# A change to a kernel

A Trainium2 kernel in Tile. Each change is traced through the code before it is run; then its result is given, and at the end why.

## The inputs

From the reference program:

~~~python
D_MODEL = 1024
BATCH = 1
SEQ = 512
DEPTH = 2
GRID_W = 64
HEAD_DIM = 64
Q_BLOCK = 128
ROPE_THETA = 10000.0
EPS = 1e-6
A_HEADS = 8
A_KV_HEADS = 2
B_HEADS = 8
B_Q_RANK = 384
B_KV_RANK = 256
B_NOPE = 64
B_ROPE = 32
B_V = 64
C_HEADS = 16
C_WIN_ROWS = 8
C_WIN_COLS = 16
D_FF = 4 * D_MODEL
A_Q = A_HEADS * HEAD_DIM
A_KV = A_KV_HEADS * HEAD_DIM
EVEN_SPLITS = (A_Q, A_Q + A_KV, A_Q + 2 * A_KV, A_Q + 2 * A_KV + B_Q_RANK,
               A_Q + 2 * A_KV + B_Q_RANK + B_KV_RANK)
EVEN_IN = A_Q + 2 * A_KV + B_Q_RANK + B_KV_RANK + B_ROPE
MIX_WIDTH = A_HEADS * HEAD_DIM + B_HEADS * B_V
C_WIDTH = C_HEADS * HEAD_DIM
N_EVEN = (DEPTH + 1) // 2
N_ODD = DEPTH // 2
kernel_name = "hybrid_gqa_mla_natten_encoder"
_drawn_inputs = setup_inputs
def setup_inputs(seed: int = 0) -> dict:
    key = jax.random.key(seed)
    ks = jax.random.split(key, 20)
    def w(k, shape, fan_in):
        return jax.random.normal(k, shape, jnp.float32) * (fan_in ** -0.5)
    def gain(k, shape):
        return 1.0 + 0.05 * jax.random.normal(k, shape, jnp.float32)
    return {
        "x": jax.random.normal(ks[0], (BATCH, SEQ, D_MODEL), jnp.float32),
        "norm_mix": gain(ks[1], (DEPTH, D_MODEL)),
        "ev_w_in": w(ks[2], (N_EVEN, D_MODEL, EVEN_IN), D_MODEL),
        "ev_a_q_norm": gain(ks[3], (N_EVEN, HEAD_DIM)),
        "ev_a_k_norm": gain(ks[4], (N_EVEN, HEAD_DIM)),
        "ev_b_q_norm": gain(ks[5], (N_EVEN, B_Q_RANK)),
        "ev_b_w_uq": w(ks[6], (N_EVEN, B_Q_RANK, B_HEADS * (B_NOPE + B_ROPE)), B_Q_RANK),
        "ev_b_kv_norm": gain(ks[7], (N_EVEN, B_KV_RANK)),
        "ev_b_w_ukv": w(ks[8], (N_EVEN, B_KV_RANK, B_HEADS * (B_NOPE + B_V)), B_KV_RANK),
        "ev_w_out": w(ks[9], (N_EVEN, MIX_WIDTH, D_MODEL), MIX_WIDTH),
        "od_w_qkv": w(ks[10], (N_ODD, D_MODEL, 3 * C_WIDTH), D_MODEL),
        "od_rpb": 0.1 * jax.random.normal(ks[11], (N_ODD, C_HEADS, 2 * C_WIN_ROWS - 1, 2 * C_WIN_COLS - 1), jnp.float32),
        "od_w_out": w(ks[12], (N_ODD, C_WIDTH, D_MODEL), C_WIDTH),
        "norm_ffn": gain(ks[13], (DEPTH, D_MODEL)),
        "ffn_w_up": w(ks[14], (DEPTH, D_MODEL, D_FF), D_MODEL),
        "ffn_w_down": w(ks[15], (DEPTH, D_FF, D_MODEL), D_FF),
        "final_norm": gain(ks[16], (D_MODEL,)),
    }
def setup_inputs(seed=0):
    import zlib
    import numpy as np
    out = dict(_drawn_inputs(seed))
    spreads = {}
    factors = {'norm_mix': 3.628,
     'ev_a_q_norm': 8.0,
     'ev_a_k_norm': 8.0,
     'ev_b_q_norm': 8.0,
     'ev_b_kv_norm': 8.0,
     'od_rpb': 7.032}
    for name, (base, spread) in spreads.items():
        noise = np.random.default_rng([zlib.crc32(name.encode()), seed]).standard_normal(out[name].shape)
        drawn = base * np.exp(spread * noise) if base else spread * noise
        out[name] = __import__('jax').numpy.asarray(drawn.astype(out[name].dtype))
    for name, factor in factors.items():
        out[name] = (out[name] * factor).astype(out[name].dtype)
    return out
~~~

## The kernel

This version passes the check below. Parts that the changes do not touch are left out, as marked.

~~~python
import math
from contextlib import ExitStack
import concourse.bass as bass
import concourse.tile as tile
from concourse import mybir
from concourse._compat import with_exitstack
F32 = mybir.dt.float32
F32R = mybir.dt.float32r
I32 = mybir.dt.int32
AF = mybir.ActivationFunctionType
ALU = mybir.AluOpType
AX = mybir.AxisListType
PSUM = bass.MemoryType.PSUM
S = 512
D = 1024
P = 128
KD = D // P
FF = 4 * D
EPS = 1e-6
NEG = -1e30
NSLOT = 30
ROWS = 8
COLS = 64
C_ID, C_I1, C_I2, C_ROPE = 0, 128, 178, 182
N_CST = C_ROPE + 4 * S
def f32(ap):
    return ap.bitcast(F32)
@with_exitstack
def encoder_kernel(ctx: ExitStack, tc: tile.TileContext, ins, out, dbg=None):
    nc = tc.nc
    PE, ACT, DVE, POOL, SP = nc.tensor, nc.scalar, nc.vector, nc.gpsimd, nc.sync
    big = ctx.enter_context(tc.tile_pool(name="big", bufs=1))
    wp = ctx.enter_context(tc.tile_pool(name="wp", bufs=3))
    scp = ctx.enter_context(tc.tile_pool(name="scp", bufs=6))
    pp = ctx.enter_context(tc.tile_pool(name="pp", bufs=4))
    tp = ctx.enter_context(tc.tile_pool(name="tp", bufs=6))
    ps = ctx.enter_context(tc.tile_pool(name="ps", bufs=1, space=PSUM))
    dr = ctx.enter_context(tc.tile_pool(name="dr", bufs=1, space=bass.MemoryType.DRAM))
    free = list(range(NSLOT))
    def take(n=1):
        assert len(free) >= n, "out of slots"
        got = [free.pop(0) for _ in range(n)]
        return got
    def give(*slots):
        free.extend(slots)
    cnt = [0]
    def nm(s):
        cnt[0] += 1
        return f"{s}_{cnt[0]}"
    class Slot:
        def __init__(self, dt=F32R):
            self.i = take()[0]
            self.t = big.tile([P, 1024], dt, tag=f"a{self.i}", name=nm("a"))
        def pair(self):
            return self.t.rearrange("p (a b) -> p a b", a=2)
        def free(self):
            give(self.i)
    def bank(tag, bufs):
        return ps.tile([P, 512], F32, tag=tag, bufs=bufs, name=nm(tag))
    def mmb():
        return bank("mm", 4)
    def sbk():
        return bank("s", 1)
    def stb():
        return bank("t", 2)
    def ob():
        return bank("o", 1)
    def scratch(dt=F32):
        return scp.tile([P, 512], dt, tag="sc", name=nm("sc"))
    def tiny(n, dt=F32):
        return tp.tile([P, n], dt, tag=f"ti{n}", name=nm("ti"))
    def keep(shape, dt, name):
        return big.tile(shape, dt, tag=name, name=name)
    cst = keep([P, C_ROPE], F32, "cst")
    ident = cst[:, C_ID : C_ID + P]
    hT = keep([P, KD, S], F32, "hT")
# ... lines 77 to 92 left out
    for half in range(2):
# ... lines 94 to 98 left out
    def gmix(l, k):
        return gT[:, 8 * l + k : 8 * l + k + 1]
    def gffn(l, k):
        return gT[:, 16 + 8 * l + k : 17 + 8 * l + k]
    def gfin(k):
        return gT[:, 32 + k : 33 + k]
# ... lines 105 to 107 left out
        DVE.tensor_scalar(yi, v.bitcast(I32), 1, None, op0=ALU.logical_shift_right)
# ... lines 109 to 111 left out
        for _ in range(3):
# ... lines 113 to 119 left out
    def chunk(parts, nk, ncol, heads=None):
        raw = wp.tile([P, 1024], F32, tag="raw", name=nm("raw"))
        r3 = raw[:, 0 : nk * ncol].rearrange("p (k n) -> p k n", k=nk)
        for lo, n, src in parts:
            SP.dma_start(r3[:, :, lo : lo + n], src)
        hi = wp.tile([P, 1024], F32R, tag="whi", name=nm("whi"))
        lo_ = wp.tile([P, 1024], F32R, tag="wlo", name=nm("wlo"))
        m = nk * ncol
        v = lambda t: t[:, 0:m].rearrange("p (k n) -> p k n", k=nk)
        if heads is None:
            ACT.activation(hi[:, 0:m], raw[:, 0:m], AF.Copy)
            DVE.tensor_tensor(lo_[:, 0:m], raw[:, 0:m], f32(hi[:, 0:m]), op=ALU.subtract)
        else:
            na, nb = heads
            hn = ncol // (na + nb)
            r4 = r3.rearrange("p k (h e) -> p k h e", h=hn)
            for e0, n, o in ((0, na, 0), (na, nb, hn * na)):
                z = [v(t)[:, :, o : o + hn * n].rearrange("p k (h e) -> p k h e", h=hn) for t in (hi, lo_)]
                src = r4[:, :, :, e0 : e0 + n]
                ACT.activation(z[0], src, AF.Copy)
                DVE.tensor_tensor(z[1], src, f32(z[0]), op=ALU.subtract)
        return v(hi), v(lo_)
    def rows(w, k0, nk):
        return w[k0 * P : (k0 + nk) * P, :].rearrange("(k p) n -> p k n", p=P)
    flip = [0]
    def group(alt):
        flip[0] ^= 1
        if alt and flip[0]:
            return [sbk(), stb(), stb(), ob()]
        return [mmb() for _ in range(4)]
    def dense(w, xk, col0, ncols, evac, kstep=2, k0=0, alt=False):
        mt = [(o, min(P, ncols - o)) for o in range(0, ncols, P)]
        banks = group(alt) if len(mt) == 4 else [mmb() for _ in mt]
        nk = len(xk)
        for kk in range(0, nk, kstep):
            n = min(kstep, nk - kk)
            hi, lo = chunk([(0, ncols, rows(w, k0 + kk, n)[:, :, col0 : col0 + ncols])], n, ncols)
            for k in range(n):
                x = xk[kk + k]
                for b, (o, m) in zip(banks, mt):
                    mm3(b[0:m, :], hi[:, k, o : o + m], lo[:, k, o : o + m], x[:, 0, :], x[:, 1, :],
                        kk + k == 0, kk + k == nk - 1)
        for j, (b, (o, m)) in enumerate(zip(banks, mt)):
            evac(j, b[0:m, :])
    def mm3(o, wh, wl, xh, xl, first, last):
        PE.matmul(o, wh, xh, start=first, stop=False)
        PE.matmul(o, wh, xl, start=False, stop=False)
        PE.matmul(o, wl, xh, start=False, stop=last)
    def split_g(src, g, dst):
        ACT.activation(dst[:, 0, :], src, AF.Copy, scale=g)
        DVE.scalar_tensor_tensor(dst[:, 1, :], src, g, f32(dst[:, 0, :]), op0=ALU.mult, op1=ALU.subtract)
    def natural(ap):
        return ap.rearrange("p (c r) -> p r c", r=ROWS)
    def sumsq_acc(k, acc, nat=False):
        sq = acc if k == 0 else scratch()
        if nat:
            ACT.activation(sq.rearrange("p (r c) -> p r c", r=ROWS), natural(hT[:, k, :]), AF.Square)
        else:
            ACT.activation(sq, hT[:, k, :], AF.Square)
        if k:
            POOL.tensor_tensor(acc, acc, sq, op=ALU.add)
    def compact_r(acc):
        b = stb()
        for i in range(4):
            PE.matmul(b[:, i : i + 1], acc[:, i * P : (i + 1) * P], ones[:, 0:1], start=True, stop=True)
        v = tiny(4)
        DVE.tensor_scalar(v, b[:, 0:4], 1.0 / D, EPS, op0=ALU.mult, op1=ALU.add)
        return rsqrt(v, 4)
    def bcast_cols(col_ap, nparts, bk):
        for i in range(4):
            PE.transpose(bk[0:nparts, i * P : (i + 1) * P], col_ap(i), ident)
    X = [Slot() for _ in range(KD)]
# ... lines 192 to 204 left out
    for s_ in xq:
# ... lines 206 to 210 left out
    rpA, rpB = Slot(F32), Slot(F32)
    for j, s_ in enumerate((rpA, rpB)):
        SP.dma_start(s_.t, ins["cst"][:, C_ROPE + 2 * S * j : C_ROPE + 2 * S * (j + 1)])
    (cosA, sinA), (cosB, sinB) = ((s_.t[:, 0:S], s_.t[:, S:]) for s_ in (rpA, rpB))
    XP = [s_.pair() for s_ in X]
    w_in = ins["ev_w_in"][0]
    sw16 = [q ^ 16 for q in range(32)]
    sw8 = [q ^ 8 for q in range(32)]
    def rope(src, cos, sin, mask, n=P):
        sh = scratch()
        DVE.stream_shuffle(sh[0:n, :], src[0:n, :], mask)
        c = scratch()
        POOL.tensor_tensor(c[0:n, :], src[0:n, :], cos[0:n, :], op=ALU.mult)
        DVE.tensor_tensor(sh[0:n, :], sh[0:n, :], sin[0:n, :], op=ALU.mult)
        DVE.tensor_tensor(c[0:n, :], c[0:n, :], sh[0:n, :], op=ALU.add)
        return c
    def stats_to_tok(bk, n, name):
        st = scratch()
        ACT.activation(st[0:n, :], bk[0:n, :], AF.Copy)
        tb = stb()
        for i in range(4):
            PE.transpose(tb[:, i * n : (i + 1) * n], st[0:n, i * P : (i + 1) * P], ident[0:n, 0:n])
        v = keep([P, 4 * n], F32, name)
        v3 = v.rearrange("p (i n) -> p i n", i=4)
        DVE.tensor_tensor(v3, tb[:, 0 : 4 * n].rearrange("p (i n) -> p i n", i=4),
                          r0sq.unsqueeze(2).to_broadcast([P, 4, n]), op=ALU.mult)
        DVE.tensor_scalar(v, v, 1.0, EPS, op0=ALU.mult, op1=ALU.add)
        y = rsqrt(v, 4 * n)
        DVE.tensor_tensor(v3, y.rearrange("p (i n) -> p i n", i=4),
                          r0.unsqueeze(2).to_broadcast([P, 4, n]), op=ALU.mult)
        return v3
    QA = [Slot() for _ in range(4)]
    st1 = ob()
    def stat(src, idx, total, lhs, bk, n):
        sq = scratch()
        ACT.activation(sq, src, AF.Square)
        PE.matmul(bk[0:n, :], lhs, sq, start=idx == 0, stop=idx == total - 1)
    def ind1(t):
        return cst[:, C_I1 + 10 * t : C_I1 + 10 * t + 10]
    def ind2(t):
        return cst[:, C_I2 + 2 * t : C_I2 + 2 * t + 2]
    def ev_q(t, b):
        stat(b, t, 5, ind1(t), st1, 10)
        qg = scratch()
        ACT.activation(qg, b, AF.Copy, scale=gT[:, 45:46])
        rt = rope(qg, cosA, sinA, sw16)
        q = QA[t].pair()
        for e in range(2):
            a, z = 64 * e, 64 * (1 - e)
            ACT.activation(q[a : a + 64, e, :], rt[a : a + 64, :], AF.Copy)
            DVE.tensor_tensor(q[z : z + 64, e, :], rt[a : a + 64, :], f32(q[a : a + 64, e, :]), op=ALU.subtract)
    dense(w_in, XP, 0, 512, ev_q)
    r0 = keep([P, 4], F32, "r0")
    r0sq = keep([P, 4], F32, "r0sq")
    DVE.tensor_copy(r0, compact_r(acc))
    DVE.tensor_tensor(r0sq, r0, r0, op=ALU.mult)
    KA = [Slot() for _ in range(2)]
    VA = Slot()
    VAv = VA.t.rearrange("p (i v e) -> p i v e", i=4, v=2)
    cqS = [Slot() for _ in range(3)]
    ckS = [Slot() for _ in range(2)]
    hold = {}
    def ev_ka(b):
        stat(b, 4, 5, ind1(4), st1, 10)
        kg = scratch()
        ACT.activation(kg, b, AF.Copy, scale=gT[:, 46:47])
# ... lines 277 to 281 left out
        bk = stb()
# ... lines 283 to 287 left out
        DVE.tensor_tensor(kn, krot, bk, op=ALU.mult)
# ... lines 289 to 294 left out
    def ev_va(b):
        vs = scratch()
        ACT.activation(vs, b, AF.Copy)
        tb = stb()
        for i in range(4):
            PE.transpose(tb[:, i * P : (i + 1) * P], vs[:, i * P : (i + 1) * P], ident)
        for i in range(4):
            src = tb[:, i * P : (i + 1) * P].rearrange("p (v e) -> p v e", v=2)
            ACT.activation(VAv[:, i, :, 0:64], src, AF.Copy, scale=r0[:, i : i + 1])
            DVE.scalar_tensor_tensor(VAv[:, i, :, 64:128], src, r0[:, i : i + 1], f32(VAv[:, i, :, 0:64]),
                                     op0=ALU.mult, op1=ALU.subtract)
    def ev_cq(t, b):
        stat2(t, b)
        split_g(b, gT[:, 40 + t : 41 + t], cqS[t].pair())
    def ev_ckv(t, b):
        stat2(3 + t, b)
        split_g(b, gT[:, 43 + t : 44 + t], ckS[t].pair())
    sqs = {}
    def stat2(t, b):
# ... lines 314 to 320 left out
        if t in (2, 4):
            if t == 2:
                sqs["bk"] = stb()
            PE.matmul(sqs["bk"][0:2, :], ind2(0 if t == 2 else 1), sq.t[:, 0:512], start=t == 2, stop=t == 4)
            sq.free()
    def ev_g1(j, b):
        if j == 0:
            ev_ka(b)
        elif j == 1:
            ev_va(b)
        else:
            ev_cq(j - 2, b)
    dense(w_in, XP, 512, 512, ev_g1)
    rpA.free()
    PTS = {}
    def attn_head(passes, scale, V, vlhs, pair_tile, odd):
        o = ob()
        for half in range(2):
            pth, ptl = Slot(), Slot()
            h3 = pth.t.rearrange("p (k q) -> p k q", k=4)
            l3 = ptl.t.rearrange("p (k q) -> p k q", k=4)
            for u in range(2):
                i = 2 * half + u
                s = sbk()
                pl = passes(i)
                for n, (lh, rh) in enumerate(pl):
                    PE.matmul(s, lh, rh, start=n == 0, stop=n == len(pl) - 1)
                t = tiny(4)
                p = pp.tile([P, 512], F32, tag="p", name=nm("p"))
                DVE.tensor_tensor_reduce(p, s, zeros.to_broadcast([P, S]), op0=ALU.add, op1=ALU.min, scale=scale(i),
                                         scalar=3e38, accum_out=t[:, 1:2])
                ACT.activation(p, p, AF.Exp, bias=t[:, 1:2], scale=-1.0, accum_out=t[:, 2:3])
                DVE.reciprocal(t[:, 3:4], t[:, 2:3])
                POOL.tensor_scalar(p, p, t[:, 3:4], 1.0, op0=ALU.mult, op1=ALU.mult)
                tb = stb()
                for k in range(4):
                    PE.transpose(tb[:, k * P : (k + 1) * P], p[:, k * P : (k + 1) * P], ident)
                t3 = tb.rearrange("p (k q) -> p k q", k=4)
                ACT.activation(h3[:, :, u * P : (u + 1) * P], t3, AF.Copy)
                DVE.tensor_tensor(l3[:, :, u * P : (u + 1) * P], t3, f32(h3[:, :, u * P : (u + 1) * P]),
                                  op=ALU.subtract)
            for k in range(4):
                for n, m3 in enumerate((h3, l3)):
                    PE.matmul(o[:, 256 * half : 256 * half + 256], vlhs(k), m3[:, k, :],
                              start=k == 0 and n == 0, stop=k == 3 and n == 1, skip_group_check=True)
            pth.free()
            ptl.free()
        fold_o(o, pair_tile, odd)
    def fold_o(o, pair_tile, odd):
        c = scratch()
        ACT.activation(c[0:64, :], o[64:128, :], AF.Copy)
        a = 64 * odd
        DVE.tensor_tensor(pair_tile[a : a + 64, :], o[0:64, :], c[0:64, :], op=ALU.add)
    def split(src, dst):
        ACT.activation(dst[:, 0, :], src, AF.Copy)
        DVE.tensor_tensor(dst[:, 1, :], src, f32(dst[:, 0, :]), op=ALU.subtract)
    O = []
    scA = hold["scA"]
    for t in range(4):
        pt = scratch()
        for e in range(2):
            h = 2 * t + e
            kv = h // 4
            q, k = QA[t].pair(), KA[kv].pair()
            attn_head(
                lambda i, q=q, k=k, e=e: [(q[:, e, i * P : (i + 1) * P], k[:, 0, :]),
                                          (q[:, e, i * P : (i + 1) * P], k[:, 1, :])],
                lambda i, h=h: scA[:, i, h : h + 1],
                VA, lambda kt, kv=kv: VAv[:, kt, kv, :], pt, e)
        QA[t].free()
        if t == 1:
            KA[0].free()
        if t == 3:
            KA[1].free()
            VA.free()
        os_ = Slot()
        split(pt, os_.pair())
        O.append(os_)
    kst = Slot()
    def ev_g2(j, b):
        if j == 0:
            ev_cq(2, b)
        elif j < 3:
            ev_ckv(j - 1, b)
        else:
            kc = scratch()
            ACT.activation(kc[0:32, :], b[0:32, :], AF.Copy)
            kr = rope(kc, cosB, sinB, sw8, 32)
            bk = stb()
            bcast_cols(lambda i: r0[:, i : i + 1].to_broadcast([P, 32]), 32, bk)
            DVE.tensor_tensor(kr[0:32, :], kr[0:32, :], bk[0:32, :], op=ALU.mult)
            kp = kst.pair()
            ACT.activation(kp[0:32, 0, :], kr[0:32, :], AF.Copy)
            DVE.tensor_tensor(kp[0:32, 1, :], kr[0:32, :], f32(kp[0:32, 0, :]), op=ALU.subtract)
    dense(w_in, XP, 1024, 416, ev_g2)
    for s_ in X:
        s_.free()
    sB = stats_to_tok(sqs["bk"], 2, "rsB")
    scB = keep([P, 4], F32, "scB")
    DVE.tensor_scalar(scB, sB[:, :, 0], -(96.0 ** -0.5), 1.0, op0=ALU.mult, op1=ALU.mult)
    bk = stb()
    bcast_cols(lambda i: sB[:, i, 1:2].to_broadcast([P, P]), P, bk)
    skvb = Slot(F32)
    ACT.activation(skvb.t[:, 0:512], bk, AF.Copy)
    w_uq, w_ukv = ins["ev_b_w_uq"][0], ins["ev_b_w_ukv"][0]
    CQ, CK = [s_.pair() for s_ in cqS], [s_.pair() for s_ in ckS]
    def projB(g):
        Q = [Slot() for _ in range(4)]
        K = [Slot() for _ in range(4)]
        V = [Slot() for _ in range(2)]
        ch = [chunk([(0, 384, rows(w_uq, 0, 2)[:, :, 384 * g : 384 * g + 384])], 2, 384, (64, 32)),
              chunk([(0, 384, rows(w_uq, 2, 1)[:, :, 384 * g : 384 * g + 384])], 1, 384, (64, 32))]
        banks = [mmb() for _ in range(3)]
        for k in range(3):
            hi, lo = (z[:, k % 2, :] for z in ch[k // 2])
            for m, b in enumerate(banks):
                sl = slice(m * P, (m + 1) * P)
                mm3(b, hi[:, sl], lo[:, sl], CQ[k][:, 0, :], CQ[k][:, 1, :], k == 0, k == 2)
        b = banks[2]
        qc = scratch()
        ACT.activation(qc, b, AF.Copy)
        qr = rope(qc, cosB, sinB, sw8)
        stg = Slot()
        split(qr, stg.pair())
        for j in range(4):
            SP.dma_start(f32(Q[j].pair()[64:96, :, :]), f32(stg.pair()[32 * j : 32 * j + 32, :, :]))
            SP.dma_start(f32(K[j].pair()[64:96, :, :]), f32(kst.pair()[0:32, :, :]))
        stg.free()
        for j in range(4):
            b, a = banks[j // 2], 64 * (j % 2)
            q = Q[j].pair()
            ACT.activation(q[0:64, 0, :], b[a : a + 64, :], AF.Copy)
            DVE.tensor_tensor(q[0:64, 1, :], b[a : a + 64, :], f32(q[0:64, 0, :]), op=ALU.subtract)
        hi, lo = chunk([(0, 512, rows(w_ukv, 0, 2)[:, :, 512 * g : 512 * g + 512])], 2, 512, (64, 64))
        banks = [mmb() for _ in range(2)]
        for k in range(2):
            for m, b in enumerate(banks):
                sl = slice(m * P, (m + 1) * P)
                mm3(b, hi[:, k, sl], lo[:, k, sl], CK[k][:, 0, :], CK[k][:, 1, :], k == 0, k == 1)
        for m in range(2):
            kn = scratch()
            DVE.tensor_tensor(kn, banks[m], skvb.t[:, 0:512], op=ALU.mult)
            for e in range(2):
                kp = K[2 * m + e].pair()
                ACT.activation(kp[0:64, 0, :], kn[64 * e : 64 * e + 64, :], AF.Copy)
                if e == 0:
                    DVE.tensor_tensor(kp[0:64, 1, :], kn[0:64, :], f32(kp[0:64, 0, :]), op=ALU.subtract)
                else:
                    hi_t = scratch(F32R)
                    ACT.activation(hi_t[64:128, :], kn[64:128, :], AF.Copy)
                    DVE.tensor_tensor(kp[0:64, 1, :], kn[64:128, :], f32(hi_t[64:128, :]), op=ALU.subtract)
        for ip in range(2):
            b = mmb()
            v = V[ip].t.rearrange("p (i h e) -> p i h e", i=2, h=4)
            for ii in range(2):
                i = 2 * ip + ii
                for k in range(2):
                    ts = slice(i * P, (i + 1) * P)
                    o = b[:, 256 * ii : 256 * ii + 256]
                    wh, wl = hi[:, k, 256:512], lo[:, k, 256:512]
                    PE.matmul(o, CK[k][:, 0, ts], wh, start=k == 0, stop=False, skip_group_check=True)
                    PE.matmul(o, CK[k][:, 0, ts], wl, start=False, stop=False, skip_group_check=True)
                    PE.matmul(o, CK[k][:, 1, ts], wh, start=False, stop=k == 1, skip_group_check=True)
                src = b[:, 256 * ii : 256 * ii + 256].rearrange("p (h e) -> p h e", h=4)
                ACT.activation(v[:, ii, :, 0:64], src, AF.Copy, scale=sB[:, i, 1:2])
                DVE.scalar_tensor_tensor(v[:, ii, :, 64:128], src, sB[:, i, 1:2], f32(v[:, ii, :, 0:64]),
                                         op0=ALU.mult, op1=ALU.subtract)
        return Q, K, V
    def attnB(g, QKV):
        Q, K, V = QKV
        vv = [s_.t.rearrange("p (i h e) -> p i h e", i=2, h=4) for s_ in V]
        for t in range(2):
            pt = scratch()
            for e in range(2):
                j = 2 * t + e
                q, k = Q[j].pair(), K[j].pair()
                def passes(i, q=q, k=k):
                    ts = slice(i * P, (i + 1) * P)
                    return [(q[0:96, 0, ts], k[0:96, 0, :]), (q[0:96, 1, ts], k[0:96, 0, :]),
                            (q[0:96, 0, ts], k[0:96, 1, :])]
                attn_head(passes, lambda i: scB[:, i : i + 1], V,
                          lambda kt, j=j: vv[kt // 2][:, kt % 2, j, :], pt, e)
                Q[j].free()
                K[j].free()
            os_ = Slot()
            split(pt, os_.pair())
            O.append(os_)
        for s_ in V:
            s_.free()
    def out_proj(w, k0, n):
        ok = [O[k].pair() for k in range(k0, k0 + n)]
        for c in range(2):
            def ev(j, b, c=c):
                m = 4 * c + j
                DVE.tensor_tensor(hT[:, m, :], hT[:, m, :], b, op=ALU.add)
            dense(w, ok, 512 * c, 512, ev, k0=k0)
    qkv = projB(0)
    attnB(0, qkv)
    qkv = projB(1)
    for s_ in cqS + ckS + [kst, skvb, rpB]:
        s_.free()
    attnB(1, qkv)
    w_out = ins["ev_w_out"][0]
    out_proj(w_out, 0, 6)
    out_proj(w_out, 6, 2)
    for s_ in O:
        s_.free()
    O.clear()
    def mlp(l, after=None):
        X = [Slot() for _ in range(KD)]
        acc = keep([P, S], F32, "acc")
        for k in range(KD):
            split_g(hT[:, k, :], gffn(l, k), X[k].pair())
            sumsq_acc(k, acc)
        xp = [s_.pair() for s_ in X]
        r2b = keep([P, S], F32, "rb")
        for stage in range(2):
            U = [Slot() for _ in range(16)]
            for c in range(4):
                def ev(j, b, c=c):
                    u = U[4 * c + j].pair()
                    t = scratch()
                    ACT.activation(t, b, AF.Relu)
                    uu = scratch()
                    POOL.tensor_tensor(uu, t, t, op=ALU.mult)
                    ACT.activation(u[:, 0, :], uu, AF.Copy)
                    DVE.tensor_tensor(u[:, 1, :], uu, f32(u[:, 0, :]), op=ALU.subtract)
                dense(ins["ffn_w_up"][l], xp, 2048 * stage + 512 * c, 512, ev, alt=True)
            if stage == 0:
                b = stb()
                PE.matmul(b, ones, acc, start=True, stop=True)
                v = scratch()
                DVE.tensor_scalar(v, b, 1.0 / D, EPS, op0=ALU.mult, op1=ALU.add)
                DVE.reciprocal(r2b, v)
            else:
                for s_ in X:
                    s_.free()
            up = [s_.pair() for s_ in U]
            for c in range(2):
                def ev(j, b, c=c):
                    m = 4 * c + j
                    t = scratch()
                    DVE.tensor_tensor(t, b, r2b, op=ALU.mult)
                    DVE.tensor_tensor(hT[:, m, :], hT[:, m, :], t, op=ALU.add)
                    if stage == 1 and after:
                        after(m)
                dense(ins["ffn_w_down"][l], up, 512 * c, 512, ev, k0=16 * stage, alt=True)
            for s_ in U:
                s_.free()
    mlp(0)
    bx = dr.tile([16, 2, P, 256], F32, name="bx")
    R = Slot(F32)
    Fi = Slot(F32)
    Fe = Slot(F32)
    rpb = ins["od_rpb"][0]
    for qr in range(8):
        SP.dma_start(R.t[16 * qr : 16 * qr + 16, 0:248],
# ... lines 578 to 592 left out
    X = [Slot() for _ in range(KD)]
# ... lines 594 to 597 left out
    XP = [s_.pair() for s_ in X]
    w_qkv = ins["od_w_qkv"][0]
    def rows_r1():
        r1 = keep([P, 4], F32, "r1")
        DVE.tensor_copy(r1, compact_r(acc))
        bk = stb()
        bcast_cols(lambda i: r1[:, i : i + 1].to_broadcast([P, P]), P, bk)
        rb = keep([P, S], F32, "rb")
        ACT.activation(rb, bk, AF.Copy)
        hold["r1"], hold["rb"] = r1, rb
    def projC(g):
        Q = [Slot() for _ in range(2)]
        QE = [scp.tile([P, 2, P], F32R, tag="qe", bufs=4, name=nm("qe")) for _ in range(2)]
        K = [Slot() for _ in range(4)]
        V = [Slot() for _ in range(2)]
        banks = [mmb() for _ in range(4)]
        for kk in range(0, KD, 2):
            src = rows(w_qkv, kk, 2)
            hi, lo = chunk([(0, 256, src[:, :, 256 * g : 256 * g + 256]),
                            (256, 256, src[:, :, D + 256 * g : D + 256 * g + 256])], 2, 512)
            for k in range(2):
                x = XP[kk + k]
                for m, b in enumerate(banks):
                    mm3(b, hi[:, k, m * P : (m + 1) * P], lo[:, k, m * P : (m + 1) * P], x[:, 0, :], x[:, 1, :],
                        kk + k == 0, kk + k == KD - 1)
        if g == 0:
            rows_r1()
        r1, rb = hold["r1"], hold["rb"]
        for t in range(2):
            qn = scratch()
            DVE.scalar_tensor_tensor(qn, banks[t], 0.125, rb, op0=ALU.mult, op1=ALU.mult)
            kn = scratch()
            DVE.tensor_tensor(kn, banks[2 + t], rb, op=ALU.mult)
            q = Q[t].pair()
            for e in range(2):
                a, z = 64 * e, 64 * (1 - e)
                ACT.activation(q[a : a + 64, e, :], qn[a : a + 64, :], AF.Copy)
                DVE.tensor_tensor(q[z : z + 64, e, :], qn[a : a + 64, :], f32(q[a : a + 64, e, :]), op=ALU.subtract)
                kt = K[2 * t + e].pair()
                ACT.activation(kt[a : a + 64, 0, :], kn[a : a + 64, :], AF.Copy)
                DVE.tensor_tensor(kt[a : a + 64, 1, :], kn[a : a + 64, :], f32(kt[a : a + 64, 0, :]), op=ALU.subtract)
                SP.dma_start(f32(kt[z : z + 64, :, :]), f32(kt[a : a + 64, :, :]))
                for z in range(2):
                    SP.dma_start(f32(QE[t][:, e, 64 * z : 64 * z + 64]), f32(q[:, e, 448 - 448 * z : 512 - 448 * z]))
        banks = [mmb() for _ in range(2)]
        for kk in range(0, KD, 4):
            hi, lo = chunk([(0, 256, rows(w_qkv, kk, 4)[:, :, 2 * D + 256 * g : 2 * D + 256 * g + 256])], 4, 256)
            for k in range(4):
                x = XP[kk + k]
                first, last = kk + k == 0, kk + k == KD - 1
                for i in range(4):
                    o = banks[i // 2][:, 256 * (i % 2) : 256 * (i % 2) + 256]
                    ts = slice(i * P, (i + 1) * P)
                    PE.matmul(o, x[:, 0, ts], hi[:, k, :], start=first and i % 2 == 0, stop=False, skip_group_check=True)
                    PE.matmul(o, x[:, 0, ts], lo[:, k, :], start=False, stop=False, skip_group_check=True)
                    PE.matmul(o, x[:, 1, ts], hi[:, k, :], start=False, stop=last, skip_group_check=True)
        for i in range(4):
            v = V[i // 2].t.rearrange("p (i h e) -> p i h e", i=2, h=4)[:, i % 2]
            src = banks[i // 2][:, 256 * (i % 2) : 256 * (i % 2) + 256].rearrange("p (h e) -> p h e", h=4)
            ACT.activation(v[:, :, 0:64], src, AF.Copy, scale=r1[:, i : i + 1])
            DVE.scalar_tensor_tensor(v[:, :, 64:128], src, r1[:, i : i + 1], f32(v[:, :, 0:64]),
                                     op0=ALU.mult, op1=ALU.subtract)
        return Q, QE, K, V
    def attnC(g, QKV):
        Q, QE, K, V = QKV
        vv = [s_.t.rearrange("p (i h e) -> p i h e", i=2, h=4) for s_ in V]
        for t in range(2):
            pt = scratch()
            for e in range(2):
                j = 2 * t + e
                hd = 4 * g + j
                bias = scp.tile([P, 2, 256], F32, tag="bias", bufs=2, name=nm("bias"))
                SP.dma_start(bias, bx[hd].rearrange("t q k -> q t k"))
                q, k = Q[t].pair(), K[j].pair()
                pth, ptl = Slot(), Slot()
                sb, pe, T1, T2 = None, None, None, None
                for n_, u in enumerate((3, 0, 1, 2)):
                    if n_ % 2 == 0:
# ... lines 676 to 683 left out
                    for n in range(2):
                        PE.matmul(s, lh, rh[n], start=n == 0, stop=n == 1, skip_group_check=True)
                    tt = tiny(4)
                    pt2 = pp.tile([P, 512], F32, tag="p", name=nm("p"))
                    sp, p = pt2[:, 0:256], pt2[:, 256:512]
                    DVE.tensor_tensor_reduce(sp, s, bias[:, 0 if u < 3 else 1, :], op0=ALU.add, op1=ALU.min,
                                             scale=-1.0, scalar=3e38, accum_out=tt[:, 0:1])
                    ACT.activation(p, sp, AF.Exp, bias=tt[:, 0:1], scale=-1.0, accum_out=tt[:, 1:2])
                    DVE.reciprocal(tt[:, 2:3], tt[:, 1:2])
                    POOL.tensor_scalar(p, p, tt[:, 2:3], 1.0, op0=ALU.mult, op1=ALU.mult)
                    if u == 3:
                        pe = p
                        T1 = stb()
                        PE.transpose(T1[:, 0:128], p[:, 0:128], ident)
                    elif u == 0:
                        PE.transpose(T1[:, 128:256], p[:, 0:128], ident)
                        PE.transpose(T1[:, 256:384], p[:, 128:256], ident)
                    elif u == 1:
                        PE.transpose(T1[:, 384:512], p[:, 0:128], ident)
                        ACT.activation(pth.t[:, 448:896], T1[:, 64:512], AF.Copy)
                        DVE.tensor_tensor(ptl.t[:, 448:896], T1[:, 64:512], f32(pth.t[:, 448:896]), op=ALU.subtract)
                        T2 = stb()
# ... lines 706 to 721 left out
                ptl.free()
                fold_o(o, pt, e)
                K[j].free()
            Q[t].free()
            os_ = Slot()
            split(pt, os_.pair())
            O.append(os_)
        for s_ in V:
            s_.free()
    for g in range(4):
        qkv = projC(g)
        if g == 3:
            for s_ in X:
                s_.free()
        attnC(g, qkv)
    out_proj(ins["od_w_out"][0], 0, 6)
    out_proj(ins["od_w_out"][0], 6, 2)
    for s_ in O:
        s_.free()
    O.clear()
    def after(m):
        if m == 0:
            hold["acc"] = keep([P, S], F32, "acc")
        sumsq_acc(m, hold["acc"], True)
    mlp(1, after)
    Y = [Slot(F32) for _ in range(4)]
    G = [Slot(F32) for _ in range(4)]
# ... lines 749 to 770 left out
        half = d // 2
# ... lines 772 to 792 left out
_INS = ["x", "norm_mix", "ev_w_in", "ev_a_q_norm", "ev_a_k_norm", "ev_b_q_norm", "ev_b_w_uq", "ev_b_kv_norm",
        "ev_b_w_ukv", "ev_w_out", "od_w_qkv", "od_rpb", "od_w_out", "norm_ffn", "ffn_w_up", "ffn_w_down",
        "final_norm"]
def kernel(**inputs):
# ... lines 797 to 801 left out
    for name in _INS + ["cst"]:
        a = np.ascontiguousarray(inputs[name] if name != "cst" else constants())
        arrays[f"in_{name}_dram"] = a
        aps[name] = nc.dram_tensor(f"in_{name}_dram", a.shape, mybir.dt.from_np(a.dtype), kind="ExternalInput").ap()
    out = nc.dram_tensor("out_0_dram", (1, S, D), F32, kind="ExternalOutput").ap()
# ... lines 807 to 811 left out
~~~

## The check

Each version is built for the chip and then run in the instruction-level simulator with its race detector on. The run must end, and the outputs must be finite and agree with the reference within bounds. A version can fail by a data race, a semaphore race, a deadlock, NaN or inf, wrong values, a read of memory that it has not written, or a refusal by the build. The simulator fills memory that was never written with NaN and refuses most reads of bytes that still belong to an earlier tile. Tile gives a tile its slot at its first write; tiles of one tag take their slots in the order in which the code first writes them, while other ready work may be reordered; a deadlock over slots is found when the kernel is built. The race detector takes semaphore waits and drains, with what follows from them, as order. Queue order serves between TensorE's matmuls and transposes, except in the row-tile case below; on another engine it does not order a compute instruction's write after an earlier compute instruction's read, whatever the distance. It also counts as data races, when nothing orders them, two engines on one PSUM bank and 32-partition quadrant, reads included; two matmuls from different row tiles of one tiling mode into one bank and quadrant; and two Pool instructions in which different Q7 cores both read or both write the same 16 partitions, the cores being counted from each operand's start partition. A wait on an engine's compute instruction covers its earlier compute instructions. Most reads of SBUF or PSUM bytes last written under another tensor's name are refused, padding included.

## Change 1, to the kernel above

~~~diff
--- before.py
+++ after.py
@@ -141,6 +141,23 @@
         return v(hi), v(lo_)
     def rows(w, k0, nk):
         return w[k0 * P : (k0 + nk) * P, :].rearrange("(k p) n -> p k n", p=P)
+    def run(gen):
+        for _ in gen:
+            pass
+    def chain(*gens):
+        for g in gens:
+            yield from g
+    def weave(main, steps, fill, start=0.0, done=1.0):
+        n, got, fl = 0, 0, list_len(fill)
+        for _ in main:
+            n += 1
+            want = fl[1] * min(1.0, max(0.0, (n / steps - start) / (done - start)))
+            while got < want and next(fl[0], None) is not None:
+                got += 1
+        for _ in fl[0]:
+            pass
+    def list_len(fill):
+        return (iter(fill[0]), fill[1])
     flip = [0]
     def group(alt):
         flip[0] ^= 1
@@ -159,8 +176,11 @@
                 for b, (o, m) in zip(banks, mt):
                     mm3(b[0:m, :], hi[:, k, o : o + m], lo[:, k, o : o + m], x[:, 0, :], x[:, 1, :],
                         kk + k == 0, kk + k == nk - 1)
+            if kk + n < nk:
+                yield 1
         for j, (b, (o, m)) in enumerate(zip(banks, mt)):
             evac(j, b[0:m, :])
+        yield 1
     def mm3(o, wh, wl, xh, xl, first, last):
         PE.matmul(o, wh, xh, start=first, stop=False)
         PE.matmul(o, wh, xl, start=False, stop=False)
@@ -259,7 +279,7 @@
             a, z = 64 * e, 64 * (1 - e)
             ACT.activation(q[a : a + 64, e, :], rt[a : a + 64, :], AF.Copy)
             DVE.tensor_tensor(q[z : z + 64, e, :], rt[a : a + 64, :], f32(q[a : a + 64, e, :]), op=ALU.subtract)
-    dense(w_in, XP, 0, 512, ev_q)
+    run(dense(w_in, XP, 0, 512, ev_q))
     r0 = keep([P, 4], F32, "r0")
     r0sq = keep([P, 4], F32, "r0sq")
     DVE.tensor_copy(r0, compact_r(acc))
@@ -330,10 +350,10 @@
             ev_va(b)
         else:
             ev_cq(j - 2, b)
-    dense(w_in, XP, 512, 512, ev_g1)
+    run(dense(w_in, XP, 512, 512, ev_g1))
     rpA.free()
     PTS = {}
-    def attn_head(passes, scale, V, vlhs, pair_tile, odd):
+    def attn_head(passes, scale, vlhs, pair_tile, odd):
         o = ob()
         for half in range(2):
             pth, ptl = Slot(), Slot()
@@ -359,13 +379,18 @@
                 ACT.activation(h3[:, :, u * P : (u + 1) * P], t3, AF.Copy)
                 DVE.tensor_tensor(l3[:, :, u * P : (u + 1) * P], t3, f32(h3[:, :, u * P : (u + 1) * P]),
                                   op=ALU.subtract)
+                if u == 0:
+                    yield 1
             for k in range(4):
                 for n, m3 in enumerate((h3, l3)):
                     PE.matmul(o[:, 256 * half : 256 * half + 256], vlhs(k), m3[:, k, :],
                               start=k == 0 and n == 0, stop=k == 3 and n == 1, skip_group_check=True)
             pth.free()
             ptl.free()
+            if half == 0:
+                yield 1
         fold_o(o, pair_tile, odd)
+        yield 1
     def fold_o(o, pair_tile, odd):
         c = scratch()
         ACT.activation(c[0:64, :], o[64:128, :], AF.Copy)
@@ -376,26 +401,25 @@
         DVE.tensor_tensor(dst[:, 1, :], src, f32(dst[:, 0, :]), op=ALU.subtract)
     O = []
     scA = hold["scA"]
-    for t in range(4):
-        pt = scratch()
-        for e in range(2):
-            h = 2 * t + e
-            kv = h // 4
-            q, k = QA[t].pair(), KA[kv].pair()
-            attn_head(
-                lambda i, q=q, k=k, e=e: [(q[:, e, i * P : (i + 1) * P], k[:, 0, :]),
-                                          (q[:, e, i * P : (i + 1) * P], k[:, 1, :])],
-                lambda i, h=h: scA[:, i, h : h + 1],
-                VA, lambda kt, kv=kv: VAv[:, kt, kv, :], pt, e)
-        QA[t].free()
-        if t == 1:
-            KA[0].free()
-        if t == 3:
-            KA[1].free()
-            VA.free()
-        os_ = Slot()
-        split(pt, os_.pair())
-        O.append(os_)
+    def attnA():
+        for t in range(4):
+            pt = scratch()
+            for e in range(2):
+                h = 2 * t + e
+                kv = h // 4
+                q, k = QA[t].pair(), KA[kv].pair()
+                yield from attn_head(
+                    lambda i, q=q, k=k, e=e: [(q[:, e, i * P : (i + 1) * P], k[:, z, :]) for z in range(2)],
+                    lambda i, h=h: scA[:, i, h : h + 1], lambda kt, kv=kv: VAv[:, kt, kv, :], pt, e)
+            QA[t].free()
+            if t == 1:
+                KA[0].free()
+            if t == 3:
+                KA[1].free()
+                VA.free()
+            os_ = Slot()
+            split(pt, os_.pair())
+            O.append(os_)
     kst = Slot()
     def ev_g2(j, b):
         if j == 0:
@@ -412,19 +436,23 @@
             kp = kst.pair()
             ACT.activation(kp[0:32, 0, :], kr[0:32, :], AF.Copy)
             DVE.tensor_tensor(kp[0:32, 1, :], kr[0:32, :], f32(kp[0:32, 0, :]), op=ALU.subtract)
-    dense(w_in, XP, 1024, 416, ev_g2)
-    for s_ in X:
-        s_.free()
-    sB = stats_to_tok(sqs["bk"], 2, "rsB")
-    scB = keep([P, 4], F32, "scB")
-    DVE.tensor_scalar(scB, sB[:, :, 0], -(96.0 ** -0.5), 1.0, op0=ALU.mult, op1=ALU.mult)
-    bk = stb()
-    bcast_cols(lambda i: sB[:, i, 1:2].to_broadcast([P, P]), P, bk)
-    skvb = Slot(F32)
-    ACT.activation(skvb.t[:, 0:512], bk, AF.Copy)
+    def prepB():
+        yield from dense(w_in, XP, 1024, 416, ev_g2)
+        for s_ in X:
+            s_.free()
+        sB = stats_to_tok(sqs["bk"], 2, "rsB")
+        scB = keep([P, 4], F32, "scB")
+        DVE.tensor_scalar(scB, sB[:, :, 0], -(96.0 ** -0.5), 1.0, op0=ALU.mult, op1=ALU.mult)
+        bk = stb()
+        bcast_cols(lambda i: sB[:, i, 1:2].to_broadcast([P, P]), P, bk)
+        skvb = Slot(F32)
+        ACT.activation(skvb.t[:, 0:512], bk, AF.Copy)
+        hold["sB"], hold["scB"], hold["skvb"] = sB, scB, skvb
+        yield 1
     w_uq, w_ukv = ins["ev_b_w_uq"][0], ins["ev_b_w_ukv"][0]
     CQ, CK = [s_.pair() for s_ in cqS], [s_.pair() for s_ in ckS]
-    def projB(g):
+    def projB(g, res):
+        sB, skvb = hold["sB"], hold["skvb"]
         Q = [Slot() for _ in range(4)]
         K = [Slot() for _ in range(4)]
         V = [Slot() for _ in range(2)]
@@ -436,6 +464,7 @@
             for m, b in enumerate(banks):
                 sl = slice(m * P, (m + 1) * P)
                 mm3(b, hi[:, sl], lo[:, sl], CQ[k][:, 0, :], CQ[k][:, 1, :], k == 0, k == 2)
+        yield 1
         b = banks[2]
         qc = scratch()
         ACT.activation(qc, b, AF.Copy)
@@ -451,12 +480,14 @@
             q = Q[j].pair()
             ACT.activation(q[0:64, 0, :], b[a : a + 64, :], AF.Copy)
             DVE.tensor_tensor(q[0:64, 1, :], b[a : a + 64, :], f32(q[0:64, 0, :]), op=ALU.subtract)
+        yield 1
         hi, lo = chunk([(0, 512, rows(w_ukv, 0, 2)[:, :, 512 * g : 512 * g + 512])], 2, 512, (64, 64))
         banks = [mmb() for _ in range(2)]
         for k in range(2):
             for m, b in enumerate(banks):
                 sl = slice(m * P, (m + 1) * P)
                 mm3(b, hi[:, k, sl], lo[:, k, sl], CK[k][:, 0, :], CK[k][:, 1, :], k == 0, k == 1)
+        yield 1
         for m in range(2):
             kn = scratch()
             DVE.tensor_tensor(kn, banks[m], skvb.t[:, 0:512], op=ALU.mult)
@@ -469,6 +500,7 @@
                     hi_t = scratch(F32R)
                     ACT.activation(hi_t[64:128, :], kn[64:128, :], AF.Copy)
                     DVE.tensor_tensor(kp[0:64, 1, :], kn[64:128, :], f32(hi_t[64:128, :]), op=ALU.subtract)
+        yield 1
         for ip in range(2):
             b = mmb()
             v = V[ip].t.rearrange("p (i h e) -> p i h e", i=2, h=4)
@@ -485,8 +517,9 @@
                 ACT.activation(v[:, ii, :, 0:64], src, AF.Copy, scale=sB[:, i, 1:2])
                 DVE.scalar_tensor_tensor(v[:, ii, :, 64:128], src, sB[:, i, 1:2], f32(v[:, ii, :, 0:64]),
                                          op0=ALU.mult, op1=ALU.subtract)
-        return Q, K, V
-    def attnB(g, QKV):
+        res.extend((Q, K, V))
+        yield 1
+    def attnB(QKV):
         Q, K, V = QKV
         vv = [s_.t.rearrange("p (i h e) -> p i h e", i=2, h=4) for s_ in V]
         for t in range(2):
@@ -498,7 +531,7 @@
                     ts = slice(i * P, (i + 1) * P)
                     return [(q[0:96, 0, ts], k[0:96, 0, :]), (q[0:96, 1, ts], k[0:96, 0, :]),
                             (q[0:96, 0, ts], k[0:96, 1, :])]
-                attn_head(passes, lambda i: scB[:, i : i + 1], V,
+                yield from attn_head(passes, lambda i: hold["scB"][:, i : i + 1],
                           lambda kt, j=j: vv[kt // 2][:, kt % 2, j, :], pt, e)
                 Q[j].free()
                 K[j].free()
@@ -507,22 +540,22 @@
             O.append(os_)
         for s_ in V:
             s_.free()
-    def out_proj(w, k0, n):
-        ok = [O[k].pair() for k in range(k0, k0 + n)]
-        for c in range(2):
-            def ev(j, b, c=c):
-                m = 4 * c + j
-                DVE.tensor_tensor(hT[:, m, :], hT[:, m, :], b, op=ALU.add)
-            dense(w, ok, 512 * c, 512, ev, k0=k0)
-    qkv = projB(0)
-    attnB(0, qkv)
-    qkv = projB(1)
-    for s_ in cqS + ckS + [kst, skvb, rpB]:
-        s_.free()
-    attnB(1, qkv)
+    def out_proj(w, c, k0, n):
+        def ev(j, b):
+            m = 4 * c + j
+            DVE.tensor_tensor(hT[:, m, :], hT[:, m, :], b, op=ALU.add)
+        yield from dense(w, [O[k].pair() for k in range(k0, k0 + n)], 512 * c, 512, ev, k0=k0)
     w_out = ins["ev_w_out"][0]
-    out_proj(w_out, 0, 6)
-    out_proj(w_out, 6, 2)
+    B0, B1 = [], []
+    def freeB():
+        for s_ in cqS + ckS + [kst, hold["skvb"], rpB]:
+            s_.free()
+        return iter(())
+    weave(attnA(), 32, (chain(prepB(), projB(0, B0)), 10))
+    weave(attnB(B0), 16, (chain(projB(1, B1), freeB(), out_proj(w_out, 0, 0, 4)), 7))
+    weave(attnB(B1), 16, (out_proj(w_out, 1, 0, 6), 3))
+    run(out_proj(w_out, 0, 4, 4))
+    run(out_proj(w_out, 1, 6, 2))
     for s_ in O:
         s_.free()
     O.clear()
@@ -545,7 +578,7 @@
                     POOL.tensor_tensor(uu, t, t, op=ALU.mult)
                     ACT.activation(u[:, 0, :], uu, AF.Copy)
                     DVE.tensor_tensor(u[:, 1, :], uu, f32(u[:, 0, :]), op=ALU.subtract)
-                dense(ins["ffn_w_up"][l], xp, 2048 * stage + 512 * c, 512, ev, alt=True)
+                run(dense(ins["ffn_w_up"][l], xp, 2048 * stage + 512 * c, 512, ev, alt=True))
             if stage == 0:
                 b = stb()
                 PE.matmul(b, ones, acc, start=True, stop=True)
@@ -564,7 +597,7 @@
                     DVE.tensor_tensor(hT[:, m, :], hT[:, m, :], t, op=ALU.add)
                     if stage == 1 and after:
                         after(m)
-                dense(ins["ffn_w_down"][l], up, 512 * c, 512, ev, k0=16 * stage, alt=True)
+                run(dense(ins["ffn_w_down"][l], up, 512 * c, 512, ev, k0=16 * stage, alt=True))
             for s_ in U:
                 s_.free()
     mlp(0)
@@ -605,7 +638,7 @@
         rb = keep([P, S], F32, "rb")
         ACT.activation(rb, bk, AF.Copy)
         hold["r1"], hold["rb"] = r1, rb
-    def projC(g):
+    def projC(g, res):
         Q = [Slot() for _ in range(2)]
         QE = [scp.tile([P, 2, P], F32R, tag="qe", bufs=4, name=nm("qe")) for _ in range(2)]
         K = [Slot() for _ in range(4)]
@@ -620,6 +653,7 @@
                 for m, b in enumerate(banks):
                     mm3(b, hi[:, k, m * P : (m + 1) * P], lo[:, k, m * P : (m + 1) * P], x[:, 0, :], x[:, 1, :],
                         kk + k == 0, kk + k == KD - 1)
+            yield 1
         if g == 0:
             rows_r1()
         r1, rb = hold["r1"], hold["rb"]
@@ -639,6 +673,7 @@
                 SP.dma_start(f32(kt[z : z + 64, :, :]), f32(kt[a : a + 64, :, :]))
                 for z in range(2):
                     SP.dma_start(f32(QE[t][:, e, 64 * z : 64 * z + 64]), f32(q[:, e, 448 - 448 * z : 512 - 448 * z]))
+        yield 1
         banks = [mmb() for _ in range(2)]
         for kk in range(0, KD, 4):
             hi, lo = chunk([(0, 256, rows(w_qkv, kk, 4)[:, :, 2 * D + 256 * g : 2 * D + 256 * g + 256])], 4, 256)
@@ -651,13 +686,16 @@
                     PE.matmul(o, x[:, 0, ts], hi[:, k, :], start=first and i % 2 == 0, stop=False, skip_group_check=True)
                     PE.matmul(o, x[:, 0, ts], lo[:, k, :], start=False, stop=False, skip_group_check=True)
                     PE.matmul(o, x[:, 1, ts], hi[:, k, :], start=False, stop=last, skip_group_check=True)
+            if kk == 0:
+                yield 1
         for i in range(4):
             v = V[i // 2].t.rearrange("p (i h e) -> p i h e", i=2, h=4)[:, i % 2]
             src = banks[i // 2][:, 256 * (i % 2) : 256 * (i % 2) + 256].rearrange("p (h e) -> p h e", h=4)
             ACT.activation(v[:, :, 0:64], src, AF.Copy, scale=r1[:, i : i + 1])
             DVE.scalar_tensor_tensor(v[:, :, 64:128], src, r1[:, i : i + 1], f32(v[:, :, 0:64]),
                                      op0=ALU.mult, op1=ALU.subtract)
-        return Q, QE, K, V
+        res.extend((Q, QE, K, V))
+        yield 1
     def attnC(g, QKV):
         Q, QE, K, V = QKV
         vv = [s_.t.rearrange("p (i h e) -> p i h e", i=2, h=4) for s_ in V]
@@ -691,6 +729,7 @@
                     ACT.activation(p, sp, AF.Exp, bias=tt[:, 0:1], scale=-1.0, accum_out=tt[:, 1:2])
                     DVE.reciprocal(tt[:, 2:3], tt[:, 1:2])
                     POOL.tensor_scalar(p, p, tt[:, 2:3], 1.0, op0=ALU.mult, op1=ALU.mult)
+                    yield 1
                     if u == 3:
                         pe = p
                         T1 = stb()
@@ -728,14 +767,17 @@
             O.append(os_)
         for s_ in V:
             s_.free()
-    for g in range(4):
-        qkv = projC(g)
-        if g == 3:
-            for s_ in X:
-                s_.free()
-        attnC(g, qkv)
-    out_proj(ins["od_w_out"][0], 0, 6)
-    out_proj(ins["od_w_out"][0], 6, 2)
+    w_out1 = ins["od_w_out"][0]
+    sets = [[] for _ in range(4)]
+    run(projC(0, sets[0]))
+    for g in range(3):
+        weave(attnC(g, sets[g]), 16, (projC(g + 1, sets[g + 1]), 7))
+    for s_ in X:
+        s_.free()
+    weave(attnC(3, sets[3]), 16, (out_proj(w_out1, 0, 0, 6), 3))
+    run(out_proj(w_out1, 1, 0, 6))
+    run(out_proj(w_out1, 0, 6, 2))
+    run(out_proj(w_out1, 1, 6, 2))
     for s_ in O:
         s_.free()
     O.clear()
~~~

### Trace

1. The hunks in diff order.
- `run`, `chain`, `weave`, `list_len` are added: Python-time interleaving of generators.
- `dense` yields after each weight chunk but the last, and once after evacuation.
- `attn_head` loses `V` and yields four times a head; it uses slots `pth`/`ptl` and tags `s`, `t`, `o`, `p`.
- `attnA`, `prepB`, `projB`, `attnB`, `out_proj` become generators. `sB`, `scB`, `skvb` go through `hold`.
- `freeB` gives back eight slots: `cqS` (3), `ckS` (2), `kst`, `skvb`, `rpB`.
- Three weaves replace the sequence, and the out projection is split by `c` and `k0`.
- The MLP wraps `dense` in `run`.
- `projC` and `attnC` yield, and four sets are woven.

2. Yield counts. `attn_head`: `u == 0` twice, `half == 0` once, the end once, so 4; `attnA` gives 32 and `attnB` 16. `prepB`: dense with nk=8, kstep 2 gives 3+1, plus 1, so 5. `projB` gives 5. Weave 1's fill is 10, as stated. `out_proj` with n=4 gives 2, so weave 2's fill is 7. With n=6 it gives 3. The constants agree.

3. Is `hold` written before it is read? `projB` reads `hold["sB"]` at its first `next`, which `chain` makes after `prepB` is exhausted. `attnB(B0)` unpacks at its first `next`, after weave 1 has drained its fill and `res.extend` has run. Closed.

4. Out of slots in weave 1? At its start these are held: X 8, rpB 1, QA 4, KA 2, VA 1, cqS 3, ckS 2, kst 1, which is 22, plus probably one `sq` slot of `stat2` (body partly left out). `projB` takes 10 when 10·n/32 > 5, so at n=17. By then X is free, as are QA[0], QA[1] and KA[0]. Held: rpB 1, QA 2, KA 1, VA 1, cqS 3, ckS 2, kst 1, skvb 1, O 2, pth/ptl 2 = 16. There are 14 free, so taking 10 works. `stg` at n=20 finds space. Closed.

5. State after weave 1. Held: rpB 1, cqS 3, ckS 2, kst 1, skvb 1, O 4, B0's ten = 22. Eight are free.

6. When does `freeB` run? The text is `chain(projB(1, B1), freeB(), out_proj(w_out, 0, 0, 4))`. `projB` and `out_proj` contain `yield`, so calling them runs nothing. `freeB` has no `yield`; it loops over `s_.free()` and ends with `return iter(())`. Python evaluates it while building the arguments, before the weave takes its first step. The eight slots are therefore given back before `projB(1)` has issued anything. The list is first-in first-out: eight truly free slots, then cqS0, cqS1, cqS2, ckS0, ckS1, kst, skvb, rpB.

7. Does anyone take those slots before their last reader? By hand for weave 2:
- To n=1: head 0, half 0 takes two true slots for `pth`, `ptl`. Then want = 7/16 > 0, so `projB(1)` starts and takes ten: Q0-3, K0, K1 from the six true slots left, then K2=cqS0, K3=cqS1, V0=cqS2, V1=ckS0.
- n=2: half 0 ends and gives its two back at the tail; want 0.875, no fill.
- To n=3: half 1 takes `pth`=ckS1 and `ptl`=kst, and the writes through `h3`, `l3` are issued for u=0. Then want 1.31 > 1, so fill step 2: `stg = Slot()` takes skvb.
The old tiles are still to be read: CK[0], CK[1] in fill steps 3 and 5, kst in the step-2 DMAs, skvb in step 4.

8. Are K2, K3, V0 harmful? Their first writes come in step 2 or later, and all CQ reads of `projB(1)` lie in step 1. These reuses follow the last reader, so they close.

9. V1 on ckS0's tag, bufs=1. In `for ip in range(2)` at ip=1, ii=0 does matmuls into `b[:, 0:256]`, and then `ACT.activation(v[:, ii, :, 0:64], src, ...)` is V1's first write. It needs the slot, which old ckS0 releases only after all its accessors. Those include the ii=1 matmuls that read `CK[0][:, 0, ts]` and `CK[0][:, 1, ts]`, which come later. Can they be moved ahead? They write `b[:, 256:512]`, the same tile and 2 KiB bank that the ii=0 ACT and DVE instructions read. The Trainium skill's PSUM page calls ACT or DVE against a PE write in one bank and quadrant a collision even at different columns, and dependencies by bank keep the matmuls after those reads. So the ACT copy waits for the slot, the slot for the ii=1 matmuls, and the matmuls for the ACT copy. That is a cycle.

10. Does `pth` on ckS1 add another? Its first write waits for CK[1]'s last reader, the same ii=1 matmuls of ip=1, which are already in the cycle. Head 0's `o` and `fold_o` hang behind it, so the main stream stops too. `stg` on skvb waits for both `kn` reads of `skvb.t`. Those scratches come after `fold_o`'s `c` in tag `sc`, whose tiles are first written in code order, and `c` waits for `pth`. This is a second tie.

11. Could this be a stale read instead? The new tile does not receive the address while the old one still has accessors, so the old bytes are not overwritten; the allocation stalls. There is no data race either, because Tile orders the slot through its release.

12. Does the result depend on hidden lines? By n=3, fifteen slots have been requested against eight true ones plus two returned. A small miscount would move which tile meets which, but premature slots would still be handed out. The sets printed in step 5 fix the total unless a hidden line keeps a slot.

13. Remaining places. O coverage: c=0 takes k 0-3 and 4-7, c=1 takes 0-5 and 6-7; complete, and O[4], O[5] exist before weave 3. `attnC` yields 16 and `projC` 7, both matching. Slots at g=2, n=1: X 8, set 8, O 4, pth/ptl 2, new set 8 = 30, exactly NSLOT. `qe` has four buffers for two sets. The inner lines of `attnC` are left out and not judged. `out_proj` is a generator everywhere it is used.

14. Weighing. The first fault is the eager `freeB()`: V1 takes the slot of `ckS[0]` while later matmuls in the same bank still read it. It follows from Python evaluation order and the slot count, on every schedule. The forecast is that the build finds a slot deadlock in the second weave.

Verdict before the run: it deadlocks (chance of passing: 4 in 100).

### Result

The version deadlocked.

~~~text
DeadlockException: Deadlock detected!
Tile a_408_1813 (needed by I-1830, InstActivation from kernel.py::379) is waiting for a slot of tag 'a26' of pool 'big' (bufs=1); all of that tag's slots are held by a_87_433.
Tile a_417_1840 (needed by I-1841, InstActivation from kernel.py::400) is waiting for a slot of tag 'a2' of pool 'big' (bufs=1); all of that tag's slots are held by a_234_1122.
Tile t_429_1900 (needed by I-1901, InstMatmult from kernel.py::377) is waiting for a slot of tag 't' of pool 'ps' (bufs=2); all of that tag's slots are held by t_413_1825, t_421_1869.
Tile a_394_1741 (needed by I-2090, InstActivation from kernel.py::517) is waiting for a slot of tag 'a25' of pool 'big' (bufs=1); all of that tag's slots are held by a_86_432.
Tile s_463_2041 (needed by I-2042, InstMatmult from kernel.py::367) is waiting for a slot of tag 's' of pool 'ps' (bufs=1); all of that tag's slots are held by s_459_2024.
Tile p_461_2029 (needed by I-2030, InstCustomDveAnt from kernel.py::370) is waiting for a slot of tag 'p' of pool 'pp' (bufs=4); all of that tag's slots are held by p_428_1895, p_437_1934, p_443_1961, p_451_1994.
Tile whi_588_2629 (needed by I-2631, InstActivation from kernel.py::130) is waiting for a slot of tag 'whi' of pool 'wp' (bufs=3); all of that tag's slots are held by whi_431_1909, whi_526_2337, whi_555_2484.
Tile mm_522_2332 (needed by I-2344, InstMatmult from kernel.py::185) is waiting for a slot of tag 'mm' of pool 'ps' (bufs=4); all of that tag's slots are held by mm_433_1915, mm_434_1916, mm_468_2083, mm_521_2331.
Tile raw_632_2856 (needed by I-2857, InstDMACopy from kernel.py::124) is waiting for a slot of tag 'raw' of pool 'wp' (bufs=3); all of that tag's slots are held by raw_587_2627, raw_622_2788, raw_625_2818.
If the tiles on a line above must be live at the same time, raise bufs= for their tag or give some of them another tag.
  line 849, in kernel: with tile.TileContext(nc) as tc:
~~~

## Trying a fix

Trace steps 6, 7 and 9 found it: eager `freeB()`. V1, a_394, waits on 'a25' held by ckS0, a_86; 'a26' and 'a2' match `pth` on ckS1 and `stg` on skvb. A lazy `freeB` also needs a later fill: 24 held plus ten exceeds 30 at n=1.

~~~diff
--- before.py
+++ after.py
@@ -551,7 +551,7 @@
         for s_ in cqS + ckS + [kst, hold["skvb"], rpB]:
             s_.free()
-        return iter(())
+        yield from ()
     weave(attnA(), 32, (chain(prepB(), projB(0, B0)), 10))
-    weave(attnB(B0), 16, (chain(projB(1, B1), freeB(), out_proj(w_out, 0, 0, 4)), 7))
+    weave(attnB(B0), 16, (chain(projB(1, B1), freeB(), out_proj(w_out, 0, 0, 4)), 7), start=0.7)
     weave(attnB(B1), 16, (out_proj(w_out, 1, 0, 6), 3))
     run(out_proj(w_out, 0, 4, 4))
~~~

`freeB` now runs once `projB(1)` is exhausted. With `start=0.7` the fill begins at n=12, where 8 + 5 + 6 = 19 slots are held; ten more give 29, and `stg` makes exactly 30. At n=13 Q2 and K2 are back and `pth`/`ptl` return the count to 29. The risk is a tag conflict in the later weaves that this deadlock hid, in left-out lines of `attnC`; the Python slot counts there already went through. Chance of passing: 86 in 100.

The patched version passed the check.

The run confirms that the build now orders every instruction and that the outputs pass the check; the patched version was not run on a chip. The patch cures the fault. It gives up the overlap of `projB(1)` with the first eleven steps of `attnB(B0)`. Neither edit was tested alone: the need for `start=0.7` rests on the slot count. The other `weave` calls pass only generators, so no like place needs mending.

## Why change 1 failed

Python evaluates a call's arguments before the call, and only a function that contains `yield` defers its body. A slot given back before its old tile's last reader is issued can get a new owner whose first write precedes that reader in the code. With one buffer the wait closes where the reader must itself follow that write, as the shared PSUM bank forces here. Before change 1 the same free loop stood after `qkv = projB(1)`, which had issued all those readers.

On a chip. The build stops while the instructions are being ordered, so no program exists and nothing reaches a chip.

The trace in hindsight. The forecast was right. Step 6 decided it, with step 7 assigning the slots and step 9 closing the wait. The recount agrees: 22 held after weave 1, eight free, and 2 + 10 + 2 + 1 = 15 requests by n=3. The result settles step 12's doubt about hidden slots and step 11's question of a stale read. Step 4's `sq` slot was a guess about left-out `stat2` lines. The second tie of step 10, through `stg` and skvb, hangs behind the first through `pth`; no printed line makes the `kn` reads wait for `stg`, so it is not shown to be a cycle of its own. It cannot form in the patched version, since skvb is freed after its readers are issued.

To carry over. When straight-line code becomes chained generators, check that every helper passed as an argument really contains a `yield`; one that frees slots without it runs at the call, and each slot's later readers must then be checked against its new owner's first write. Once the free is late again, recount the slots for the overlap.
